# Reordering the GLU phase's operand splits, activation cuts and partial-product evacuations across the Scalar, Vector and GpSimd queues

A Trainium2 kernel in raw Bass, reviewed for correctness before it was run.

## The reference

~~~python
import math
import jax, jax.numpy as jnp
from jax import lax
import numpy as np
D_MODEL = 1024
BATCH = 1
SEQ = 512
DEPTH = 1
DEC_BATCH = 1
DEC_SEQ = 64
PAST_LEN = 512
CHUNK = 64
SSM_WIDTH = D_MODEL
SSM_GROUP = 16
SSM_GROUPS = SSM_WIDTH // SSM_GROUP
SSM_STATE = 64
N_HEADS = 16
HEAD_DIM = 64
N_KV_HEADS = 4
Q_PER_KV = N_HEADS // N_KV_HEADS
ATT_WIDTH = N_HEADS * HEAD_DIM
KV_WIDTH = N_KV_HEADS * HEAD_DIM
WINDOW = 128
WIN_CHUNKS = WINDOW // CHUNK
N_MEM = 256
X_HEADS = 4
X_HEAD_DIM = D_MODEL // X_HEADS
X_WIDTH = X_HEADS * X_HEAD_DIM
D_FF = 4 * D_MODEL
EPS = 1e-6
NEG_INF = -1e30
OFF_Q = SSM_WIDTH
OFF_K = OFF_Q + ATT_WIDTH
OFF_V = OFF_K + KV_WIDTH
OFF_GS = OFF_V + KV_WIDTH
OFF_GA = OFF_GS + D_MODEL
IN_WIDTH = OFF_GA + D_MODEL
kernel_name = "hybrid_s5_swa_streaming_step"
def rmsnorm(x, g):
    x32 = x.astype(jnp.float32)
    y = x32 * lax.rsqrt(jnp.mean(x32 * x32, axis=-1, keepdims=True) + EPS) * g.astype(jnp.float32)
    return y.astype(x.dtype)
def cmul(ar, ai, br, bi):
    return ar * br - ai * bi, ar * bi + ai * br
def alibi_slopes():
    h = jnp.arange(1, N_HEADS + 1, dtype=jnp.float32)
    return jnp.exp2(-8.0 * h / N_HEADS)
def ssm_discretize(a_re, a_im, log_dt, b_re, b_im):
    dt = jnp.exp(log_dt.astype(jnp.float32))[:, None]
    ar = a_re.astype(jnp.float32)
    ai = a_im.astype(jnp.float32)
    mag = jnp.exp(dt * ar)
    abar_re = mag * jnp.cos(dt * ai)
    abar_im = mag * jnp.sin(dt * ai)
    den = ar * ar + ai * ai
    nr = abar_re - 1.0
    ni = abar_im
    f_re = (nr * ar + ni * ai) / den
    f_im = (ni * ar - nr * ai) / den
    br = b_re.astype(jnp.float32)
    bi = b_im.astype(jnp.float32)
    bbar_re, bbar_im = cmul(f_re[..., None], f_im[..., None], br, bi)
    return abar_re, abar_im, bbar_re, bbar_im
def scan_combine(e1, e2):
    a1r, a1i, b1r, b1i = e1
    a2r, a2i, b2r, b2i = e2
    ar, ai = cmul(a2r, a2i, a1r, a1i)
    br, bi = cmul(a2r, a2i, b1r, b1i)
    return ar, ai, br + b2r, bi + b2i
def ssm_block(u, h_re, h_im, disc, c_re, c_im):
    abar_re, abar_im, bbar_re, bbar_im = disc
    bsz, length = u.shape[0], u.shape[1]
    ug = u.reshape(bsz, length, SSM_GROUPS, SSM_GROUP)
    bu_re = jnp.einsum('blgk,gpk->blgp', ug, bbar_re)
    bu_im = jnp.einsum('blgk,gpk->blgp', ug, bbar_im)
    ah_re, ah_im = cmul(abar_re, abar_im, h_re, h_im)
    bu_re = bu_re.at[:, 0].add(ah_re)
    bu_im = bu_im.at[:, 0].add(ah_im)
    a_re = jnp.broadcast_to(abar_re, bu_re.shape)
    a_im = jnp.broadcast_to(abar_im, bu_im.shape)
    _, _, s_re, s_im = lax.associative_scan(scan_combine, (a_re, a_im, bu_re, bu_im), axis=1)
    y = (jnp.einsum('blgp,gkp->blgk', s_re, c_re.astype(jnp.float32))
         - jnp.einsum('blgp,gkp->blgk', s_im, c_im.astype(jnp.float32)))
    return y.reshape(bsz, length, SSM_WIDTH), s_re[:, -1], s_im[:, -1]
def ssm_prompt(u, disc, c_re, c_im):
    bsz, length = u.shape[0], u.shape[1]
    n_chunks = length // CHUNK
    ub = u.reshape(bsz, n_chunks, CHUNK, SSM_WIDTH).transpose(1, 0, 2, 3)
    h0 = jnp.zeros((bsz, SSM_GROUPS, SSM_STATE), jnp.float32)
    def step(carry, u_blk):
        y_blk, hr, hi = ssm_block(u_blk, carry[0], carry[1], disc, c_re, c_im)
        return (hr, hi), y_blk
    (h_re, h_im), y = lax.scan(step, (h0, h0), ub)
    return y.transpose(1, 0, 2, 3).reshape(bsz, length, SSM_WIDTH), h_re, h_im
def band_attention(q, k, v, key_valid, sinks):
    nq, ns = q.shape[2], k.shape[2]
    scores = jnp.einsum('bnqkrd,bnskd->bnkrqs', q, k).astype(jnp.float32) * (HEAD_DIM ** -0.5)
    dist = jnp.abs(WINDOW + jnp.arange(nq)[:, None] - jnp.arange(ns)[None, :]).astype(jnp.float32)
    slopes = alibi_slopes().reshape(N_KV_HEADS, Q_PER_KV)[:, :, None, None]
    scores = scores - slopes * dist
    scores = jnp.where(key_valid[None, :, None, None, None, :], scores, NEG_INF)
    sink = sinks.astype(jnp.float32).reshape(N_KV_HEADS, Q_PER_KV)[:, :, None, None]
    m = jnp.maximum(jnp.max(scores, axis=-1, keepdims=True), sink)
    p = jnp.exp(scores - m)
    denom = jnp.sum(p, axis=-1, keepdims=True) + jnp.exp(sink - m)
    probs = (p / denom).astype(v.dtype)
    return jnp.einsum('bnkrqs,bnskd->bnqkrd', probs, v)
def swa_prompt(q, k, v, sinks):
    bsz, length = q.shape[0], q.shape[1]
    n_chunks = length // CHUNK
    qb = q.reshape(bsz, n_chunks, CHUNK, N_KV_HEADS, Q_PER_KV, HEAD_DIM)
    def band(t):
        tp = jnp.pad(t, ((0, 0), (WINDOW, 0), (0, 0), (0, 0)))
        blocks = tp.reshape(bsz, n_chunks + WIN_CHUNKS, CHUNK, N_KV_HEADS, HEAD_DIM)
        return jnp.concatenate([blocks[:, w:w + n_chunks] for w in range(WIN_CHUNKS + 1)], axis=2)
    key_pos = jnp.arange(n_chunks)[:, None] * CHUNK - WINDOW + jnp.arange(WINDOW + CHUNK)[None, :]
    out = band_attention(qb, band(k), band(v), key_pos >= 0, sinks)
    return out.reshape(bsz, length, ATT_WIDTH), k[:, -WINDOW:], v[:, -WINDOW:]
def swa_sample(q, k, v, cache_k, cache_v, sinks):
    bsz, nq = q.shape[0], q.shape[1]
    kk = jnp.concatenate([cache_k, k], axis=1)
    vv = jnp.concatenate([cache_v, v], axis=1)
    qb = q.reshape(bsz, 1, nq, N_KV_HEADS, Q_PER_KV, HEAD_DIM)
    valid = jnp.ones((1, WINDOW + nq), dtype=bool)
    out = band_attention(qb, kk[:, None], vv[:, None], valid, sinks)
    return out.reshape(bsz, nq, ATT_WIDTH), kk[:, -WINDOW:], vv[:, -WINDOW:]
def cross_attention(h, mk, mv, w_xq, w_xo):
    bsz, length = h.shape[0], h.shape[1]
    q = (h @ w_xq).reshape(bsz, length, X_HEADS, X_HEAD_DIM)
    s = jnp.einsum('blhd,bmhd->bhlm', q, mk).astype(jnp.float32) * (X_HEAD_DIM ** -0.5)
    p = jax.nn.softmax(s, axis=-1).astype(mv.dtype)
    o = jnp.einsum('bhlm,bmhd->blhd', p, mv).reshape(bsz, length, X_WIDTH)
    return o @ w_xo
def layer_forward(x, lp, mem_kv, ssm_h, win_kv):
    bsz, length = x.shape[0], x.shape[1]
    h = rmsnorm(x, lp['norm_mix_pre'])
    z = h @ lp['w_in']
    u, q, k, v, g_s, g_a = jnp.split(z, [OFF_Q, OFF_K, OFF_V, OFF_GS, OFF_GA], axis=-1)
    q = q.reshape(bsz, length, N_HEADS, HEAD_DIM)
    k = k.reshape(bsz, length, N_KV_HEADS, HEAD_DIM)
    v = v.reshape(bsz, length, N_KV_HEADS, HEAD_DIM)
    disc = ssm_discretize(lp['ssm_a_re'], lp['ssm_a_im'], lp['ssm_log_dt'], lp['ssm_b_re'], lp['ssm_b_im'])
    u32 = u.astype(jnp.float32)
    if ssm_h is None:
        y_ssm, h_re, h_im = ssm_prompt(u32, disc, lp['ssm_c_re'], lp['ssm_c_im'])
        att, win_k, win_v = swa_prompt(q, k, v, lp['attn_sinks'])
    else:
        y_ssm, h_re, h_im = ssm_block(u32, ssm_h[0], ssm_h[1], disc, lp['ssm_c_re'], lp['ssm_c_im'])
        att, win_k, win_v = swa_sample(q, k, v, win_kv[0], win_kv[1], lp['attn_sinks'])
    y_ssm = jax.nn.gelu(y_ssm + lp['ssm_d'].astype(jnp.float32) * u32)
    y_ssm = (y_ssm * jax.nn.sigmoid(y_ssm @ lp['w_glu'])).astype(x.dtype)
    mixed = jax.nn.sigmoid(g_s) * (y_ssm @ lp['p_ssm']) + jax.nn.sigmoid(g_a) * (att @ lp['p_att'])
    x = x + rmsnorm(mixed @ lp['w_out'], lp['norm_mix_post'])
    h = rmsnorm(x, lp['norm_x_pre'])
    x = x + rmsnorm(cross_attention(h, mem_kv[0], mem_kv[1], lp['w_xq'], lp['w_xo']), lp['norm_x_post'])
    h = rmsnorm(x, lp['norm_ff_pre'])
    x = x + rmsnorm(jnp.square(jax.nn.relu(h @ lp['w_ff1'])) @ lp['w_ff2'], lp['norm_ff_post'])
    return x, (win_k, win_v, h_re, h_im)
def setup_inputs(seed: int = 0) -> dict:
    key = jax.random.key(seed)
    ks = iter(jax.random.split(key, 48))
    f32 = jnp.float32
    def nrm(shape, scale):
        return jax.random.normal(next(ks), shape, f32) * scale
    def gain():
        return 1.0 + nrm((DEPTH, D_MODEL), 0.05)
    a_im = jnp.pi * jnp.arange(SSM_STATE, dtype=f32)
    return {
        'x_prompt': nrm((BATCH, SEQ, D_MODEL), 1.0),
        'x_sample': nrm((DEC_BATCH, DEC_SEQ, D_MODEL), 1.0),
        'mem_prompt': nrm((BATCH, N_MEM, D_MODEL), 1.0),
        'cache_win_k': nrm((DEPTH, DEC_BATCH, WINDOW, N_KV_HEADS, HEAD_DIM), 1.0),
        'cache_win_v': nrm((DEPTH, DEC_BATCH, WINDOW, N_KV_HEADS, HEAD_DIM), 1.0),
        'state_ssm_re': nrm((DEPTH, DEC_BATCH, SSM_GROUPS, SSM_STATE), 0.3),
        'state_ssm_im': nrm((DEPTH, DEC_BATCH, SSM_GROUPS, SSM_STATE), 0.3),
        'cache_mem_k': nrm((DEPTH, DEC_BATCH, N_MEM, X_HEADS, X_HEAD_DIM), 1.0),
        'cache_mem_v': nrm((DEPTH, DEC_BATCH, N_MEM, X_HEADS, X_HEAD_DIM), 1.0),
        'norm_mix_pre': gain(),
        'norm_mix_post': gain(),
        'w_in': nrm((DEPTH, D_MODEL, IN_WIDTH), D_MODEL ** -0.5),
        'ssm_a_re': -0.5 + nrm((DEPTH, SSM_GROUPS, SSM_STATE), 0.01),
        'ssm_a_im': a_im + nrm((DEPTH, SSM_GROUPS, SSM_STATE), 0.01),
        'ssm_log_dt': jax.random.uniform(next(ks), (DEPTH, SSM_GROUPS), f32, math.log(1e-3), math.log(1e-1)),
        'ssm_b_re': nrm((DEPTH, SSM_GROUPS, SSM_STATE, SSM_GROUP), (2 * SSM_GROUP) ** -0.5),
        'ssm_b_im': nrm((DEPTH, SSM_GROUPS, SSM_STATE, SSM_GROUP), (2 * SSM_GROUP) ** -0.5),
        'ssm_c_re': nrm((DEPTH, SSM_GROUPS, SSM_GROUP, SSM_STATE), SSM_STATE ** -0.5),
        'ssm_c_im': nrm((DEPTH, SSM_GROUPS, SSM_GROUP, SSM_STATE), SSM_STATE ** -0.5),
        'ssm_d': nrm((DEPTH, SSM_WIDTH), 1.0),
        'w_glu': nrm((DEPTH, SSM_WIDTH, SSM_WIDTH), SSM_WIDTH ** -0.5),
        'attn_sinks': nrm((DEPTH, N_HEADS), 0.5),
        'p_ssm': nrm((DEPTH, SSM_WIDTH, D_MODEL), SSM_WIDTH ** -0.5),
        'p_att': nrm((DEPTH, ATT_WIDTH, D_MODEL), ATT_WIDTH ** -0.5),
        'w_out': nrm((DEPTH, D_MODEL, D_MODEL), D_MODEL ** -0.5),
        'norm_x_pre': gain(),
        'norm_x_post': gain(),
        'norm_mem': gain(),
        'w_xq': nrm((DEPTH, D_MODEL, X_WIDTH), D_MODEL ** -0.5),
        'w_xk': nrm((DEPTH, D_MODEL, X_WIDTH), D_MODEL ** -0.5),
        'w_xv': nrm((DEPTH, D_MODEL, X_WIDTH), D_MODEL ** -0.5),
        'w_xo': nrm((DEPTH, X_WIDTH, D_MODEL), X_WIDTH ** -0.5),
        'norm_ff_pre': gain(),
        'norm_ff_post': gain(),
        'w_ff1': nrm((DEPTH, D_MODEL, D_FF), D_MODEL ** -0.5),
        'w_ff2': nrm((DEPTH, D_FF, D_MODEL), D_FF ** -0.5),
    }
def reference(x_prompt, x_sample, mem_prompt, cache_win_k, cache_win_v, state_ssm_re, state_ssm_im,
              cache_mem_k, cache_mem_v, norm_mix_pre, norm_mix_post, w_in, ssm_a_re, ssm_a_im, ssm_log_dt,
              ssm_b_re, ssm_b_im, ssm_c_re, ssm_c_im, ssm_d, w_glu, attn_sinks, p_ssm, p_att, w_out,
              norm_x_pre, norm_x_post, norm_mem, w_xq, w_xk, w_xv, w_xo, norm_ff_pre, norm_ff_post,
              w_ff1, w_ff2):
    params = dict(norm_mix_pre=norm_mix_pre, norm_mix_post=norm_mix_post, w_in=w_in,
                  ssm_a_re=ssm_a_re, ssm_a_im=ssm_a_im, ssm_log_dt=ssm_log_dt, ssm_b_re=ssm_b_re,
                  ssm_b_im=ssm_b_im, ssm_c_re=ssm_c_re, ssm_c_im=ssm_c_im, ssm_d=ssm_d, w_glu=w_glu,
                  attn_sinks=attn_sinks, p_ssm=p_ssm, p_att=p_att, w_out=w_out,
                  norm_x_pre=norm_x_pre, norm_x_post=norm_x_post, norm_mem=norm_mem,
                  w_xq=w_xq, w_xk=w_xk, w_xv=w_xv, w_xo=w_xo,
                  norm_ff_pre=norm_ff_pre, norm_ff_post=norm_ff_post, w_ff1=w_ff1, w_ff2=w_ff2)
    bp = mem_prompt.shape[0]
    xp, xs = x_prompt, x_sample
    wkp, wvp, srp, sip, mkp, mvp = [], [], [], [], [], []
    wks, wvs, srs, sis = [], [], [], []
    for l in range(DEPTH):
        lp = {name: arr[l] for name, arr in params.items()}
        mm = rmsnorm(mem_prompt, lp['norm_mem'])
        mk = (mm @ lp['w_xk']).reshape(bp, N_MEM, X_HEADS, X_HEAD_DIM)
        mv = (mm @ lp['w_xv']).reshape(bp, N_MEM, X_HEADS, X_HEAD_DIM)
        xp, (k_p, v_p, hr_p, hi_p) = layer_forward(xp, lp, (mk, mv), None, None)
        ssm_h = (state_ssm_re[l].astype(jnp.float32), state_ssm_im[l].astype(jnp.float32))
        xs, (k_s, v_s, hr_s, hi_s) = layer_forward(xs, lp, (cache_mem_k[l], cache_mem_v[l]), ssm_h,
                                                  (cache_win_k[l], cache_win_v[l]))
        wkp.append(k_p); wvp.append(v_p); srp.append(hr_p); sip.append(hi_p)
        mkp.append(mk); mvp.append(mv)
        wks.append(k_s); wvs.append(v_s); srs.append(hr_s); sis.append(hi_s)
    y_prompt, y_sample = xp, xs
    win_k_prompt = jnp.stack(wkp)
    win_v_prompt = jnp.stack(wvp)
    ssm_re_prompt = jnp.stack(srp)
    ssm_im_prompt = jnp.stack(sip)
    mem_k_prompt = jnp.stack(mkp)
    mem_v_prompt = jnp.stack(mvp)
    win_k_sample = jnp.stack(wks)
    win_v_sample = jnp.stack(wvs)
    ssm_re_sample = jnp.stack(srs)
    ssm_im_sample = jnp.stack(sis)
    return (y_prompt, y_sample, win_k_prompt, win_v_prompt, ssm_re_prompt, ssm_im_prompt,
            mem_k_prompt, mem_v_prompt, win_k_sample, win_v_sample, ssm_re_sample, ssm_im_sample)
_drawn_inputs = setup_inputs
def setup_inputs(seed=0):
    import zlib
    import numpy as np
    out = dict(_drawn_inputs(seed))
    spreads = {}
    factors = {'ssm_a_re': 54.385, 'attn_sinks': 6.217}
    for name, (base, spread) in spreads.items():
        noise = np.random.default_rng([zlib.crc32(name.encode()), seed]).standard_normal(out[name].shape)
        drawn = base * np.exp(spread * noise) if base else spread * noise
        out[name] = __import__('jax').numpy.asarray(drawn.astype(out[name].dtype))
    for name, factor in factors.items():
        out[name] = (out[name] * factor).astype(out[name].dtype)
    return out
~~~

## The kernel before

This version passed the check below.

Parts that the change does not touch are left out, as marked.

~~~python
import math
from contextlib import ExitStack
import concourse.bass as bass
from concourse import mybir
F32 = mybir.dt.float32
F32R = mybir.dt.float32r
I32 = mybir.dt.int32
ACT = mybir.ActivationFunctionType
ALU = mybir.AluOpType
AX = mybir.AxisListType
P = 128
D = 1024
KT = D // P
TP, TS = 512, 64
TT = TP + TS
HT = TT // 2
EPS = 1e-6
NMEM = 256
CH = 64
NKV, HD = 4, 64
KV = NKV * HD
PAIRS = 32
SB = 4
NB = TT // SB
NBP = TP // SB
PB = 4
MAGIC = 1.5 * 2.0 ** 23
TWO_PI = 2 * math.pi
# ... lines 29 to 31 left out
T_Z, T_PATT, T_GLU, T_PSSM, T_WOUT = 0, 36, 44, 52, 60
T_XK, T_XV, T_XQ, T_XO, T_FF = 68, 76, 84, 92, 100
QUARTERS = 4
T_END = T_FF + 16 * QUARTERS
AHEAD = 3
STEP_READY, PHASE_READY, TURNS_READY, FACTORS_READY = 1, 2, 3, 4
SSM_SLABS = {m: list(range(12 + 3 * m, 15 + 3 * m)) for m in range(8)}
G_MIX_PRE, G_MIX_POST, G_X_PRE, G_X_POST, G_MEM, G_FF_PRE, G_FF_POST, G_D = range(8)
VEC_ROWS = ("norm_mix_pre", "norm_mix_post", "norm_x_pre", "norm_x_post", "norm_mem", "norm_ff_pre", "norm_ff_post",
# ... lines 41 to 55 left out
def build(nc, a):
    ds = bass.ds
    ctx = ExitStack()
    with ctx:
        def at(off, name, shape, dt=F32):
            with ExitStack() as s:
                if off:
                    s.enter_context(nc.sbuf_tensor(f"below_{name}", [P, off // 4], F32))
                return s.enter_context(nc.sbuf_tensor(name, shape, dt))
# ... lines 65 to 106 left out
        sq = at(N0, "sq", [P, 2, TT])
        raw = at(N0 + 2 * TT * 4, "raw", [P, 2, TT])
        z = at(Z0, "z", [P, 20, TT])
        Q0 = Z0 + 8 * TT * 4
# ... lines 111 to 158 left out
        thl = at(N0 + 4 * TT * 4 + 1664, "thl", [P, 3, PAIRS])
        earg = raw
        sc = [at(A0 + b * 6144, f"sc{b}", [P, 8, 192]) for b in range(2)]
        kx = at(S0 + 42016, "kx", [P, 2, TT])
# ... lines 163 to 245 left out
        gp = ctx.enter_context(nc.psum_tensor("gp", [P, 4, 512], F32))
        sp_ = ctx.enter_context(nc.psum_tensor("sp", [P, 4, 512], F32))
        gates = nc.dram_tensor("gates_scratch", (16, P, TT), F32).ap()
        u_away = nc.dram_tensor("u_scratch", (8, P, TT), F32).ap()
        t_away = nc.dram_tensor("t_scratch", (8, P, CH), F32).ap()
        y_away = nc.dram_tensor("y_scratch", (8, P, TT), F32).ap()
        x2_away = nc.dram_tensor("x2_scratch", (P, 4, D), F32).ap()
# ... lines 253 to 265 left out
        def sem(name):
            return ctx.enter_context(nc.semaphore(name))
# ... lines 268 to 291 left out
        in_l = sem("in_l")
        raw_ready = sem("raw_ready")
        const_ready = sem("const_ready")
        ones_ready = sem("ones_ready")
# ... lines 296 to 412 left out
        UNITS = ("h", 0, 1, 2, 3)
        FF2_BANK = ({"h": gp[:, 0, :], 0: sp_[:, 0, :], 1: sp_[:, 1, :], 2: sp_[:, 2, :], 3: sp_[:, 3, :]},
                    {"h": gp[:, 0, :], 0: gp[:, 1, :], 1: gp[:, 2, :], 2: gp[:, 3, :], 3: sp_[:, 0, :]})
        ROWS = (0, 1, "h", 2, 3)
        FIRST_HALF = {"h": gp[:, 0, :], 0: gp[:, 1, :], 1: gp[:, 2, :], 2: gp[:, 3, :], 3: sp_[:, 0, :]}
        OUT_BANK = ((FIRST_HALF, {0: sp_[:, 1, :], 1: sp_[:, 2, :], "h": sp_[:, 3, :], 2: gp[:, 2, :], 3: gp[:, 3, :]}),
                    (FIRST_HALF, {0: sp_[:, 1, :], 1: sp_[:, 2, :], "h": sp_[:, 3, :], 2: gp[:, 0, :], 3: gp[:, 1, :]}))
        T_OUT = (T_WOUT, T_XO)
        TURN_BANK = (sp_[:, 2:4], sp_[:, 2:4], sp_[:, 2:4], gp[:, 0:2])
        MIX_BANK = (gp[:, 0:2], sp_[:, 2:4], sp_[:, 0:2], sp_[:, 2:4])
        KV_BANK = [[gp[:, 2 * (n % 2) + m, :] for m in range(2)] for n in range(4)]
        FIRST = (gp[:, 2], gp[:, 3], gp[:, 0], gp[:, 1])
        SECOND = (sp_[:, 2], sp_[:, 3], sp_[:, 0], sp_[:, 1])
        PATT_BANK = [(gp[:, j, 0:256], sp_[:, j, 0:320]) for j in range(4)] + \
                    [(gp[:, 2 * (j % 2), 0:256], gp[:, 2 * (j % 2) + 1, 0:320]) for j in range(4)]
        ROW_BANKS = ({0: sp_[:, 0:2], 1: sp_[:, 0:2], "h": sp_[:, 2:4], 2: sp_[:, 0:2], 3: sp_[:, 2:4]},
                     {0: sp_[:, 0:2], 1: sp_[:, 2:4], "h": sp_[:, 0:2], 2: sp_[:, 2:4], 3: sp_[:, 0:2]})
        FF1_PAIR = (None, None, None, None, "g1", "g0", "s", "g1")
        PAIR = {"g0": gp[:, 0:2], "g1": gp[:, 2:4], "s": sp_[:, 2:4]}
# ... lines 432 to 441 left out
        PRODUCTS = ("RA0", "RA1", "T2", "T1", "T3", "RB1", "T4")
        OPERANDS = ("RA", "T2", "T1", "T3", "RB1", "T4")
# ... lines 444 to 455 left out
        def glu_comb_at(n, name):
            return 4 * n + ("T3", "T2", "T1", "T4").index(name) + 1
        def glu_raw(n):
            return tuple(wraw[raw_slot(T_GLU + 2 + 2 * n + e)] for e in range(2))
        def glu_place(n, name):
            return {"RA": (2, 0, 8), "T1": (0, 0, 4), "T3": (0, 4, 8), "T2": (3, 0, 4), "RB1": (1, 0, 4),
                    "T4": (3 if n % 2 else 1, 4, 8)}[name]
        def glu_place_free(n, name):
            if name == "T4":
                return (g_count(T_GLU + 2), g_count(T_GLU), glu_product_at(0, "T4"))[n]
            if n == 0:
                return g_count(T_GLU + {"RA": -1, "T2": 0, "T1": 1, "T3": 1, "RB1": 2}[name])
            return glu_product_at(n - 1, "RA1" if name == "RA" else name)
        def glu_source(n, name):
            ra, rb = glu_raw(n)
            if name == "RA":
                return ra[:]
            if name in ("RB1", "T1"):
                return rb[:, 4:8, :] if name == "RB1" else rb[:, 0:4, :]
            return zcomb[:, ("T3", "T2", "T4").index(name), :].rearrange("p (k c) -> p k c", k=4)
        def glu_kept_at(n, name):
            return kept, 3 * n + ("p1", "p16", "p5").index(name) + 1
        def glu_join_at(n, name):
            return joined, 3 * n + ("12", "21", "11").index(name) + 1
        def in_order(k):
# ... lines 481 to 489 left out
        def comb_at(q, p, name):
            return 12 + 4 * (4 * (q - 1) + p) + ("T3", "T2", "T1", "T4").index(name) + 1
        def pair_raw(p):
            return (wraw[3], wraw[4]) if p % 2 else (wraw[0], wraw[1])
        def operand_place(p, name):
            return {"RA": (0, 0, 8), "T1": (2, 0, 4), "T3": (2, 4, 8), "T2": (1, 0, 4), "RB1": (3, 0, 4),
                    "T4": (3 if p % 2 else 1, 4, 8)}[name]
        def operand_source(p, name):
            if name == "RA":
                return pair_raw(p)[0][:]
            if name == "RB1":
                return pair_raw(p)[1][:, 4:8, :]
            return comb[:, ("T1", "T3", "T2", "T4").index(name), :].rearrange("p (k c) -> p k c", k=4)
        PAIR_BANK = ((sp_[:, 1, 0:HT], sp_[:, 2, 0:HT], sp_[:, 3, 0:HT]),
                     (gp[:, 1, 0:HT], gp[:, 0, 0:HT], gp[:, 2, 0:HT]))
# ... lines 505 to 534 left out
        N_RAW = 16
        SUMS = 4
        ACT_BEFORE = {T_Z: 0, T_PATT: 36, T_GLU: 36, T_PSSM: 41, T_XK: 41, T_XQ: 49}
        DVE_BEFORE = {T_Z: 0, T_PATT: 0, T_GLU: 8, T_PSSM: 8, T_WOUT: 16, T_XK: 16, T_XQ: 16, T_XO: 24, T_FF: 24}
# ... lines 539 to 733 left out
        def _(pool):
# ... lines 735 to 817 left out
            pool.wait_ge(evac_act, 20)
            pool.wait_ge(h_ready, 7)
            for half in range(2):
                there = slice(64 - 64 * half, 128 - 64 * half)
                g.tensor_copy(kx[64 * half:64 * half + 64], z[there, 16:18, :]).then_inc(kx_ready, 1)
                pool.wait_ge(kx_ready, half + 1)
            pool.wait_ge(gemm_done, T_PATT)
            for par in range(2):
                last = g.memset(sc[1][:, par::2, 64 * par:64 * par + 64], -1e30)
            last.then_inc(sc_cleared, 1)
            pool.wait_ge(va_cp, 2)
            for half in range(2):
                there = slice(64 - 64 * half, 128 - 64 * half)
                g.tensor_copy(ksx[64 * half:64 * half + 64], ks[there]).then_inc(kx_ready, 1)
                pool.wait_ge(kx_ready, half + 3)
            for n in range(9):
                pool.wait_ge(rden_ready, n + 1)
                if n:
                    pool.wait_ge(inv_ps, n)
                g.tensor_copy(rdenx[:], rden[:, n % 2, :].unsqueeze(2).broadcast_to([P, 8, HD])).then_inc(rdenx_ready, 1)
            def glu_combine(n):
                ra, rb = glu_raw(n)
                def free(name):
                    if n:
                        pool.wait_ge(wl_done, glu_operand_at(n - 1, name))
                for e in range(2):
                    t = T_GLU + 2 + 2 * n + e
                    pool.wait_ge(w_loaded[raw_slot(t)], 16 * raw_uses(t))
                free("T3")
                g.tensor_tensor(glu_source(n, "T3"), rb[:, 4:8, :], rb[:, 0:4, :], ALU.add).then_inc(comb_ready, 1)
                free("T2")
                pool.wait_ge(comb_ready, glu_comb_at(n, "T3"))
                g.tensor_tensor(glu_source(n, "T2"), glu_source(n, "T3"), ra[:, 0:4, :], ALU.add).then_inc(comb_ready, 1)
                g.tensor_tensor(rb[:, 0:4, :], rb[:, 0:4, :], ra[:, 0:4, :], ALU.add).then_inc(comb_ready, 1)
                free("T4")
                pool.wait_ge(comb_ready, glu_comb_at(n, "T2"))
                g.tensor_tensor(glu_source(n, "T4"), glu_source(n, "T2"), ra[:, 4:8, :], ALU.add).then_inc(comb_ready, 1)
            for n in range(3):
                glu_combine(n)
            pool.wait_ge(x2_stored, 16)
            pool.wait_ge(xnr_ready, 10)
            def combine(q, p):
                ra, rb = pair_raw(p)
                t = T_FF + 16 * q + 2 * p
                def free(name):
                    if p:
                        pool.wait_ge(wl_done, operand_at(q, p - 1, name))
                    elif q > 1:
                        pool.wait_ge(wl_done, operand_at(q - 1, 3, name))
                def block(name):
                    return operand_source(p, name)
                for e in range(2):
                    pool.wait_ge(w_loaded[raw_slot(t + e)], 16 * raw_uses(t + e))
                free("T3")
                g.tensor_tensor(block("T3"), rb[:, 4:8, :], rb[:, 0:4, :], ALU.add).then_inc(comb_ready, 1)
                free("T2")
                pool.wait_ge(comb_ready, comb_at(q, p, "T3"))
                g.tensor_tensor(block("T2"), block("T3"), ra[:, 0:4, :], ALU.add).then_inc(comb_ready, 1)
                free("T1")
                g.tensor_tensor(block("T1"), rb[:, 0:4, :], ra[:, 0:4, :], ALU.add).then_inc(comb_ready, 1)
                free("T4")
                pool.wait_ge(comb_ready, comb_at(q, p, "T2"))
                g.tensor_tensor(block("T4"), block("T2"), ra[:, 4:8, :], ALU.add).then_inc(comb_ready, 1)
            for q in range(1, QUARTERS):
                for p in range(4):
                    combine(q, p)
            def gain(u, c):
                if c == 0:
                    pool.wait_ge(ssq_ready, u + 1)
                else:
                    pool.wait_ge(ff2_evac, 37 + u)
                g.tensor_tensor(o_tile(u, c), o_tile(u, 0) if c == 0 else s_tile(u), gff[:, 512 * c:512 * c + 512], ALU.mult) \
                 .then_inc(gained, 1)
            pool.wait_ge(gff_loaded, 16)
            for c in range(2):
                for u in range(4 - c):
                    gain(u, c)
# ... lines 895 to 899 left out
        def _(act):
# ... lines 901 to 952 left out
            def cut_h(dst, src):
                n_raw[0] += 1
                act.wait_ge(raw_ready, n_raw[0])
                s_.activation(dst, src, ACT.Copy).then_inc(in_h, 1)
            def evac_z(t, j):
# ... lines 958 to 1190 left out
            def gate_sig(n):
                act.wait_ge(gate_loaded[n % 2], 16 * (n // 2 + 1))
                if n >= 2:
                    act.wait_ge(evac_dve, n - 1)
                s_.activation(gsig[:, n % 2], gate[:, n % 2], ACT.Sigmoid).then_inc(gsig_ready, 1)
            def glu_operand_h(n, name):
                if name in ("RA", "RB1"):
                    t = T_GLU + 2 + 2 * n + (name == "RB1")
                    act.wait_ge(w_loaded[raw_slot(t)], 16 * raw_uses(t))
# ... lines 1200 to 1204 left out
            def glu_keep(n, name):
                product, dst, bank, use = {"p1": ("RA0", p_1, 0, "12"), "p16": ("T2", p_16, 0, "11"),
                                           "p5": ("T1", p_5, 2, "21")}[name]
                act.wait_ge(gemm_done, glu_product_at(n, product))
                if n:
                    act.wait_ge(*glu_join_at(n - 1, use))
                s_.activation(dst[:], PAIR_BANK[n % 2][bank], ACT.Copy).then_inc(kept, 1)
            def z_sum_h(name):
# ... lines 1213 to 1220 left out
                    act.wait_ge(suml_done, 3)
                dst = zsH[name] if name == "S3" else zsH[name][:]
                s_.activation(dst, zsum[name][:], ACT.Copy).then_inc(sumh_done, 1)
            def glu_sigmoid(j):
                act.wait_ge(gemm_done, g_count(T_GLU + j + 1))
                s_.activation(halves(raw[:, j % 2]), result(j), ACT.Sigmoid).then_inc(evac_act, 1)
            def glu_cut_h(j):
                cut_h(aH[:, j, :], sq[:, j % 2])
            for j in range(8):
                if 1 <= j < 7:
                    split_h(T_PATT + j + AHEAD, j + AHEAD)
                if j == 7:
                    glu_operand_h(0, "RA")
                if j == 0:
                    gate_sig(0)
                    act.wait_ge(y_loaded, 16 * 64)
                    for k in range(KT - 1):
                        s_.activation(z[:, k, :], z[:, k, :], ACT.Gelu_apprx_tanh)
                    seq(s_.activation(z[:, KT - 1, :], z[:, KT - 1, :], ACT.Gelu_apprx_tanh))
                s_.activation(bH[:, j, :].rearrange("p (c s) -> p c s", s=SB), by_time(z[:, j, :]), ACT.Copy).then_inc(in_h, 1)
                if j:
                    gate_sig(j)
            z_sum_h("S2")
            glu_operand_h(0, "T2")
            z_sum_h("S1")
            glu_sigmoid(0)
            glu_operand_h(0, "T1")
            glu_operand_h(0, "T3")
            glu_cut_h(0)
            glu_sigmoid(1)
            z_sum_h("S3")
            for n in range(3):
                glu_keep(n, "p1")
                if n == 0:
                    glu_operand_h(0, "RB1")
                    glu_operand_h(0, "T4")
                    z_sum_h("S4")
                else:
                    glu_cut_h(2 * n + 1)
                    glu_cut_h(2 * n)
                    if n < 2:
                        glu_operand_h(n + 1, "RA")
                    else:
                        split_h(T_PSSM, 0)
                glu_keep(n, "p16")
                act.wait_ge(*glu_join_at(n, "12"))
                s_.activation(raw[:, 0, 0:HT], raw[:, 0, 0:HT], ACT.Sigmoid)
                if n == 1:
                    glu_operand_h(2, "T2")
                glu_keep(n, "p5")
                if n == 0:
                    glu_operand_h(1, "RA")
                    glu_operand_h(1, "T2")
                    glu_cut_h(1)
                if n < 2:
                    for name in ("T1", "T3", "RB1"):
                        glu_operand_h(n + 1, name)
                else:
                    split_h(T_PSSM + 1, 1)
                    split_h(T_PSSM + 2, 2)
                act.wait_ge(*glu_join_at(n, "11"))
                s_.activation(raw[:, 1], raw[:, 1], ACT.Sigmoid).then_inc(evac_act, 1)
                act.wait_ge(gemm_done, glu_product_at(n, "T4"))
                s_.activation(raw[:, 0, HT:TT], PAIR_BANK[n % 2][0], ACT.Sigmoid).then_inc(out22_done, 1)
                if n < 2:
                    glu_operand_h(n + 1, "T4")
            glu_cut_h(7)
            glu_cut_h(6)
            gate_sig(8)
            gate_sig(9)
            for j in range(8):
                split_h(T_PSSM + j + AHEAD, j + AHEAD)
                if 1 <= j < 7:
                    gate_sig(9 + j)
                cut_h(uH[:, j, 0:TT], raw[:, j % 2])
            def mem_norm(i):
                act.wait_ge(mem_loaded[i], 16)
                seq(s_.activation(memn[i][:], memr[i][:], ACT.Square, accum_out=memss[:, i:i + 1]))
                s_.activation(memss[:, 2 + i:3 + i], memss[:, i:i + 1], ACT.Sqrt, bias=eps[:, 0:1], scale=1.0 / D) \
                  .then_inc(mn_ready, 1)
            def mem_cut(i):
                act.wait_ge(mm_ps, i + 1)
                for k in range(KT):
                    last = s_.activation(mmH[:, k, i * P:(i + 1) * P], sp_[:, 2 + k // 4, (k % 4) * P:(k % 4 + 1) * P],
                                         ACT.Copy, scale=gains[:, 8 * G_MEM + k:8 * G_MEM + k + 1])
                last.then_inc(mmh_done, 1)
            def square_out(g, c, u, n):
                act.wait_ge(*out_done(g, c, u))
                src = out_tile(g, c, u)
                done, i = ((ss0_ready, 0), (ss1_ready, 1))[c]
                s_.activation(ndump[g][0:src.shape[0], 0:512], src, ACT.Square, accum_out=stat(i, u)).then_inc(done, 1)
                act.wait_ge(done, 5 * g + n)
            def out_root(g, u, n):
                square_out(g, 1, u, n)
                s_.activation(stat(3, u), stat(1, u), ACT.Sqrt, bias=stat(2, u), scale=1.0 / D).then_inc(r3_ready, 1)
            def x2_root(g, u, n):
                act.wait_ge(x2_ready, 5 * g + n)
                rows = row_tokens(u)[1]
                s_.activation(ndump[g][0:rows], x_row(u), ACT.Square, accum_out=stat(5, u)).then_inc(ss4_ready, 1)
                act.wait_ge(ss4_ready, 5 * g + n)
                s_.activation(stat(6, u), stat(5, u), ACT.Sqrt, bias=eps[0:rows, 0:1], scale=1.0 / D).then_inc(r4_ready, 1)
            def rows_h(g, u, n):
                act.wait_ge(rows_ps, 5 * g + n)
                t0, rows = row_tokens(u)
# ... lines 1325 to 1482 left out
            def operand_h(q, p, name):
                if name in ("RA", "RB1"):
                    t = T_FF + 16 * q + 2 * p + (name == "RB1")
                    act.wait_ge(w_loaded[raw_slot(t)], 16 * raw_uses(t))
# ... lines 1487 to 1492 left out
                elif p:
                    act.wait_ge(gemm_done, product_at(q, p - 1, "RA1" if name == "RA" else name))
                else:
                    act.wait_ge(gemm_done, g_count(T_FF + 16 * q - {"RA": 3, "T2": 2, "T4": 2, "T1": 1, "T3": 1, "RB1": 0}[name]))
                i, k0, k1 = operand_place(p, name)
                s_.activation(wH2[i][:, k0:k1, :], operand_source(p, name), ACT.Copy).then_inc(wh_done, 1)
            def keep(q, p, name):
                product, dst, bank, use = {"p1": ("RA0", p_1, 0, "12"), "p16": ("T2", p_16, 0, "11"),
                                           "p5": ("T1", p_5, 2, "21")}[name]
                act.wait_ge(gemm_done, product_at(q, p, product))
                if 4 * q + p > 4:
                    act.wait_ge(joined, join_at(q, p, use)[1] - 3)
                s_.activation(dst[:], PAIR_BANK[p % 2][bank], ACT.Copy).then_inc(kept, 1)
            def out_22(q, p):
                act.wait_ge(gemm_done, product_at(q, p, "T4"))
                s_.activation(raw[:, 0, HT:TT], PAIR_BANK[p % 2][0], ACT.Relu).then_inc(out22_done, 1)
            def pair_square(q, p, e):
                n = 8 * q + 2 * p + 2 - e
# ... lines 1511 to 1513 left out
                else:
                    act.wait_ge(*join_at(q, p, "12"))
                    act.wait_ge(*last_at(q, p))
                r = raw[:, 1] if e else raw[:, 0, 0:HT]
                seq(s_.activation(r, r, ACT.Relu))
                act.wait_ge(in_l, IN_FF + n - 2)
                s_.activation(sq[:, e], raw[:, e], ACT.Square).then_inc(raw_ready, 1)
                act.wait_ge(raw_ready, N_RAW + n)
                s_.activation(fH[:, 2 * p + e, 0:TT], sq[:, e], ACT.Copy).then_inc(in_h, 1)
            def sum_h(i):
                act.wait_ge(sum_ready, SUMS + max(i, 2))
                if i == 1:
                    act.wait_ge(gemm_done, g_count(T_FF + 8))
                src = (sq, raw, stmp, raw)[i - 1]
                dst = bH[:, 0:4, HT:TT] if i == 1 else sumH[(0, 1, 0, 2)[i - 1]][:]
                s_.activation(dst, four(src), ACT.Copy).then_inc(sumh_done, 1)
            for q in range(QUARTERS):
                for p in range(4 if q else 0):
# ... lines 1532 to 1539 left out
                    if p < 3:
                        operand_h(q, p + 1, "RA")
                    else:
                        split_h(T_FF + 16 * q + 8, 0)
# ... lines 1544 to 1549 left out
                    if p < 3:
                        for name in ("T1", "T3", "RB1", "T4"):
                            operand_h(q, p + 1, name)
                    else:
# ... lines 1554 to 1558 left out
                for j in range(0 if q else 8):
# ... lines 1560 to 1563 left out
                    act.wait_ge(in_l, IN_FF + 8 * q + j - 1)
                    s_.activation(sq[:, j % 2], raw[:, j % 2], ACT.Square).then_inc(raw_ready, 1)
                    act.wait_ge(raw_ready, N_RAW + 8 * q + j + 1)
                    s_.activation(fH[:, j, 0:TT], sq[:, j % 2], ACT.Copy).then_inc(in_h, 1)
                for j in range(8):
# ... lines 1569 to 1587 left out
        def _(dve):
# ... lines 1589 to 1853 left out
            for k in range(KT):
                cut_l(late(aL, k), late_slab(k), late(aH, k))
            def glu_operand_l(n, name):
                dve.wait_ge(wh_done, glu_operand_at(n, name))
                i, k0, k1 = glu_place(n, name)
# ... lines 1859 to 1867 left out
            for j in range(8):
                if 1 <= j < 7:
                    split_l(T_PATT + j + AHEAD, j + AHEAD)
                if j == 7:
                    glu_operand_l(0, "RA")
                natural = "p (c s) -> p c s"
                if j:
# ... lines 1875 to 1888 left out
            def glu_gated(j):
                n = (j - 2) // 2
                if j < 2:
                    dve.wait_ge(evac_act, ACT_BEFORE[T_GLU] + j + 1)
                elif j % 2:
                    dve.wait_ge(evac_act, ACT_BEFORE[T_GLU] + 2 + n + 1)
                else:
                    dve.wait_ge(out22_done, n + 1)
                dve.wait_ge(in_l, n_in[0])
                v.tensor_tensor(sq[:, j % 2].rearrange(natural, s=SB), raw[:, j % 2].rearrange(natural, s=SB), by_time(z[:, j, :]),
                                ALU.mult).then_inc(raw_ready, 1)
            def glu_cut_l(j):
                cut_l(aL[:, j, :], sq[:, j % 2], aH[:, j, :])
            def glu_out_12(n):
                dve.wait_ge(*glu_kept_at(n, "p1"))
                dve.wait_ge(gemm_done, glu_product_at(n, "RA1"))
                dve.wait_ge(raw_ready, 2 * n + (2 if n else 1))
                v.tensor_tensor(raw[:, 0, 0:HT], PAIR_BANK[n % 2][1], p_1[:], ALU.add).then_inc(joined, 1)
            def glu_out_21(n):
                dve.wait_ge(*glu_kept_at(n, "p5"))
                dve.wait_ge(gemm_done, glu_product_at(n, "T3"))
                dve.wait_ge(raw_ready, 2 * n + 2)
                v.tensor_tensor(raw[:, 1, HT:TT], p_5[:], PAIR_BANK[n % 2][0], ALU.subtract).then_inc(joined, 1)
            def glu_out_11(n):
                dve.wait_ge(*glu_kept_at(n, "p16"))
                dve.wait_ge(gemm_done, glu_product_at(n, "RB1"))
                v.tensor_tensor(raw[:, 1, 0:HT], PAIR_BANK[n % 2][2], p_16[:], ALU.subtract).then_inc(joined, 1)
            z_sum_l("S2")
            glu_operand_l(0, "T2")
            z_sum_l("S1")
            glu_gated(0)
            glu_operand_l(0, "T1")
            glu_operand_l(0, "T3")
            glu_cut_l(0)
            z_sum_l("S3")
            for n in range(3):
                if n:
                    glu_gated(2 * n + 1)
                    glu_gated(2 * n)
                    glu_operand_l(n, "T4")
                glu_out_12(n)
                if n == 0:
                    glu_operand_l(0, "RB1")
                    z_sum_l("S4")
                    glu_operand_l(0, "T4")
                    glu_gated(1)
                else:
                    glu_cut_l(2 * n + 1)
                    glu_cut_l(2 * n)
                    if n < 2:
                        for name in ("RA", "T2", "T1"):
                            glu_operand_l(n + 1, name)
                    else:
                        split_l(T_PSSM, 0)
                glu_out_21(n)
                if n == 0:
                    glu_operand_l(1, "RA")
                    glu_operand_l(1, "T2")
                elif n == 1:
                    glu_operand_l(2, "T3")
                else:
                    split_l(T_PSSM + 1, 1)
                glu_out_11(n)
                if n == 0:
                    glu_cut_l(1)
                    glu_operand_l(1, "T1")
                    glu_operand_l(1, "T3")
                if n < 2:
                    glu_operand_l(n + 1, "RB1")
            glu_gated(7)
            glu_gated(6)
            split_l(T_PSSM + 2, 2)
            glu_cut_l(7)
            glu_cut_l(6)
            for j in range(8):
                split_l(T_PSSM + j + AHEAD, j + AHEAD)
                dve.wait_ge(gsig_ready, 8 + j + 1)
                dve.wait_ge(gemm_done, g_count(T_PSSM + j + 1))
                v.tensor_tensor(halves(sq[:, j % 2]), result(j), halves(gsig[:, j % 2]), ALU.mult).then_inc(evac_dve, 1)
                dve.wait_ge(evac_dve, 8 + j + 1)
                dve.wait_ge(in_l, n_in[0])
                v.tensor_tensor(raw[:, j % 2], sq[:, j % 2], m1[:, j, :], ALU.add).then_inc(raw_ready, 1)
                n_in[0] += 1
                dve.wait_ge(in_h, n_in[0])
                v.tensor_tensor(uH[:, j, TT:TT + TS], raw[:, j % 2, TP:TT], uH[:, j, TP:TT], ALU.subtract)
                v.tensor_tensor(uL[:, j, :], raw[:, j % 2, 0:TP], uH[:, j, 0:TP], ALU.subtract).then_inc(in_l, 1)
            def mem_scale(i):
                dve.wait_ge(mn_ready, i + 1)
                seq(v.reciprocal(memss[:, 4 + i:5 + i], memss[:, 2 + i:3 + i]))
                v.tensor_scalar(memn[i][:], memr[i][:], memss[:, 4 + i:5 + i], None, ALU.mult).then_inc(memr_used, 1)
            def mem_cut(i):
                dve.wait_ge(mmh_done, i + 1)
                for k in range(KT):
                    c = slice(i * P, (i + 1) * P)
                    last = v.scalar_tensor_tensor(mmL[:, k, c], sp_[:, 2 + k // 4, (k % 4) * P:(k % 4 + 1) * P],
                                                  gains[:, 8 * G_MEM + k:8 * G_MEM + k + 1], mmH[:, k, c],
                                                  ALU.mult, ALU.subtract)
                last.then_inc(mml_done, 1)
            def out_gain(g, c, u):
                if c == 0:
                    dve.wait_ge(ss0_ready, 5 * g + (5 if u == "h" else u + 1))
                else:
                    dve.wait_ge(ss1_ready, 5 * g + ROWS.index(u) + 1)
                src = out_tile(g, c, u)
                v.tensor_tensor(o_row(g, u)[:, 512 * c:512 * c + 512], src, (g1, g3)[g][0:src.shape[0], 512 * c:512 * c + 512], ALU.mult) \
                 .then_inc(og_ready, 1)
            def half_sum(g, c):
# ... lines 1996 to 2203 left out
            def out_12(q, p):
                dve.wait_ge(*kept_at(q, p, "p1"))
                dve.wait_ge(gemm_done, product_at(q, p, "RA1"))
                dve.wait_ge(raw_ready, N_RAW + 8 * q + 2 * p)
                v.tensor_tensor(raw[:, 0, 0:HT], PAIR_BANK[p % 2][1], p_1[:], ALU.add).then_inc(joined, 1)
            def out_21(q, p):
                dve.wait_ge(*kept_at(q, p, "p5"))
                dve.wait_ge(gemm_done, product_at(q, p, "T3"))
                v.tensor_tensor(raw[:, 1, HT:TT], p_5[:], PAIR_BANK[p % 2][0], ALU.subtract).then_inc(joined, 1)
            def out_11(q, p):
                dve.wait_ge(*kept_at(q, p, "p16"))
                dve.wait_ge(gemm_done, product_at(q, p, "RB1"))
                v.tensor_tensor(raw[:, 1, 0:HT], PAIR_BANK[p % 2][2], p_16[:], ALU.subtract).then_inc(joined, 1)
            def a_block(m, k, low):
                return (bL if low else bH)[:, 4 * k:4 * k + 4, HT * m:HT * m + HT]
            def form_sums(step):
                s1r, s3r = four(sq), four(raw)
                if step == 0:
                    dve.wait_ge(in_l, IN_FF + 8)
# ... lines 2223 to 2249 left out
            for q in range(QUARTERS):
                for p in range(4 if q else 0):
# ... lines 2252 to 2257 left out
                    if p < 3:
                        operand_l(q, p + 1, "RA")
                    else:
                        split_l(T_FF + 16 * q + 8, 0)
                    out_12(q, p)
                    if p < 3:
                        operand_l(q, p + 1, "T2")
                        operand_l(q, p + 1, "T1")
                    else:
                        split_l(T_FF + 16 * q + 9, 1)
# ... lines 2268 to 2279 left out
                for j in range(0 if q else 8):
                    t = T_FF + 16 * q + j
                    dve.wait_ge(gemm_done, g_count(t + 1))
                    if j >= 2:
                        dve.wait_ge(raw_ready, N_RAW + 8 * q + j - 1)
                    if q == 0 and j < 4:
                        v.tensor_scalar(raw[:, j % 2, 0:256], FIRST[j][:, 0:256], 0.0, None, ALU.max)
                        v.tensor_scalar(raw[:, j % 2, 256:TT], SECOND[j][:, 0:320], 0.0, None, ALU.max).then_inc(evac_dve, 1)
                    else:
                        v.tensor_scalar(halves(raw[:, j % 2]), pair(j), 0.0, None, ALU.max).then_inc(evac_dve, 1)
                    if q or j:
                        split_l(t + AHEAD, j + AHEAD)
# ... lines 2292 to 2315 left out
        def _(pe):
# ... lines 2317 to 2452 left out
            MIXED, SAME = ((1, 0), (0, 1)), ((0, 0), (1, 1))
# ... lines 2454 to 2660 left out
            def glu_free(n):
                pe.wait_ge(*glu_join_at(n, "11"))
                pe.wait_ge(out22_done, n + 1)
            def glu_products(n):
                lower, upper = slice(0, HT), slice(HT, TT)
                left = {"RA0": (bH, bL, 0, lower), "RA1": (bH, bL, 4, lower), "T2": (zsH["S2"], zsL["S2"], 0, lower),
                        "T1": (zsH["S1"], zsL["S1"], 0, lower), "T3": (bH, bL, 0, upper),
                        "RB1": (zsH["S4"], zsL["S4"], 0, lower), "T4": (bH, bL, 4, upper)}
                bank = dict(zip(PRODUCTS, (PAIR_BANK[n % 2][i] for i in (0, 1, 0, 2, 0, 2, 0))))
                for name in PRODUCTS:
                    operand = {"RA0": "RA", "RA1": "RA"}.get(name, name)
                    pe.wait_ge(wl_done, glu_operand_at(n, operand))
                    if n == 0 and name in ("T2", "T1", "T3", "RB1"):
                        pe.wait_ge(suml_done, {"T2": 1, "T1": 2, "T3": 3, "RB1": 4}[name])
                    if name == "T2":
                        pe.wait_ge(*glu_kept_at(n, "p1"))
# ... lines 2677 to 2680 left out
                    if name == "T4":
                        pe.wait_ge(*glu_join_at(n, "21"))
                    i, k0, _ = glu_place(n, operand)
                    k0 += 4 * (name == "RA1")
                    yH, yL, kk, c = left[name]
                    for k in range(4):
                        for w, y in ((wH[i], yH), (wH[i], yL), (wL[i], yH)):
                            last = mm(bank[name], w[:, k0 + k, :], y[:, kk + k, c],
                                      start=(name in ("RA0", "RA1", "T1") and k == 0 and w is wH[i] and y is yH),
                                      stop=(k == 3 and w is wL[i]), skip_group_check=True)
                    last.then_inc(gemm_done, 1)
# ... lines 2692 to 2955 left out
            EV = DVE_BEFORE[T_FF]
# ... lines 2957 to 2972 left out
            def pair_products(q, p):
                lower = slice(0, HT)
                upper = slice(HT, TT)
                left = {"RA0": ((bH, bL), 0, lower), "RA1": ((bH, bL), 4, lower), "T4": ((bH, bL), 4, upper),
                        "T1": ((bH, bL), 0, upper), "T2": ((sumH[0], sumL[0]), 0, lower), "T3": ((sumH[1], sumL[1]), 0, lower),
                        "RB1": ((sumH[2], sumL[2]), 0, lower)}
                bank = dict(zip(PRODUCTS, (PAIR_BANK[p % 2][i] for i in (0, 1, 0, 2, 0, 2, 0))))
                for name in PRODUCTS:
                    operand = {"RA0": "RA", "RA1": "RA"}.get(name, name)
                    pe.wait_ge(wl_done, operand_at(q, p, operand))
                    if name == "T2":
# ... lines 2984 to 2993 left out
                    for k in range(4):
                        for w, y in ((wH2[i], yH), (wH2[i], yL), (wL2[i], yH)):
                            last = mm(bank[name], w[:, k0 + k, :], y[:, kk + k, c],
                                      start=(name in ("RA0", "RA1", "T1") and k == 0 and w is wH2[i] and y is yH),
                                      stop=(k == 3 and w is wL2[i]), skip_group_check=True)
                    last.then_inc(gemm_done, 1)
# ... lines 3000 to 3057 left out
_INS = ["x_prompt", "x_sample", "mem_prompt", "cache_win_k", "cache_win_v", "state_ssm_re", "state_ssm_im",
# ... lines 3059 to 3062 left out
_OUTS = [("y_prompt", (1, 512, 1024)), ("y_sample", (1, 64, 1024)), ("win_k_prompt", (1, 1, 128, 4, 64)),
# ... lines 3064 to 3067 left out
def kernel(**inputs):
# ... lines 3069 to 3073 left out
    for name in _INS:
        arr = np.ascontiguousarray(inputs[name])
        arrays[f"in_{name}"] = arr
        aps[name] = nc.dram_tensor(f"in_{name}", arr.shape, mybir.dt.from_np(arr.dtype), kind="ExternalInput").ap()
    for name, shape in _OUTS:
        aps[name] = nc.dram_tensor(f"out_{name}", shape, F32, kind="ExternalOutput").ap()
# ... lines 3080 to 3083 left out
~~~

## The change

The seven-product GLU stage keeps its arithmetic but reorders three engine queues around the TensorE product stream. ScalarE copies `p16` and `p5` out of PSUM sooner, and interleaves the cuts of the previous pair between those copies. VectorE forms `glu_out_12` and `glu_out_21` sooner, and splits each `T4` operand inside the trip that uses it. GpSimd holds back its third weight combination until VectorE has finished the two gating multiplies of the first pair, so the two engines do not compete for SBUF there.

~~~diff
--- before.py
+++ after.py
@@ -852,8 +852,10 @@
                 free("T4")
                 pool.wait_ge(comb_ready, glu_comb_at(n, "T2"))
                 g.tensor_tensor(glu_source(n, "T4"), glu_source(n, "T2"), ra[:, 4:8, :], ALU.add).then_inc(comb_ready, 1)
             for n in range(3):
+                if n == 2:
+                    pool.wait_ge(raw_ready, 4)
                 glu_combine(n)
             pool.wait_ge(x2_stored, 16)
             pool.wait_ge(xnr_ready, 10)
             def combine(q, p):
@@ -1255,23 +1257,26 @@
                     glu_operand_h(0, "RB1")
                     glu_operand_h(0, "T4")
                     z_sum_h("S4")
                 else:
-                    glu_cut_h(2 * n + 1)
-                    glu_cut_h(2 * n)
+                    glu_operand_h(n, "T4")
                     if n < 2:
                         glu_operand_h(n + 1, "RA")
                     else:
                         split_h(T_PSSM, 0)
                 glu_keep(n, "p16")
-                act.wait_ge(*glu_join_at(n, "12"))
-                s_.activation(raw[:, 0, 0:HT], raw[:, 0, 0:HT], ACT.Sigmoid)
-                if n == 1:
-                    glu_operand_h(2, "T2")
+                if n:
+                    glu_cut_h(2 * n + 1)
                 glu_keep(n, "p5")
                 if n == 0:
                     glu_operand_h(1, "RA")
-                    glu_operand_h(1, "T2")
+                else:
+                    glu_cut_h(2 * n)
+                act.wait_ge(*glu_join_at(n, "12"))
+                s_.activation(raw[:, 0, 0:HT], raw[:, 0, 0:HT], ACT.Sigmoid)
+                if n < 2:
+                    glu_operand_h(n + 1, "T2")
+                if n == 0:
                     glu_cut_h(1)
                 if n < 2:
                     for name in ("T1", "T3", "RB1"):
                         glu_operand_h(n + 1, name)
@@ -1281,10 +1286,8 @@
                 act.wait_ge(*glu_join_at(n, "11"))
                 s_.activation(raw[:, 1], raw[:, 1], ACT.Sigmoid).then_inc(evac_act, 1)
                 act.wait_ge(gemm_done, glu_product_at(n, "T4"))
                 s_.activation(raw[:, 0, HT:TT], PAIR_BANK[n % 2][0], ACT.Sigmoid).then_inc(out22_done, 1)
-                if n < 2:
-                    glu_operand_h(n + 1, "T4")
             glu_cut_h(7)
             glu_cut_h(6)
             gate_sig(8)
             gate_sig(9)
@@ -1924,38 +1927,37 @@
             for n in range(3):
                 if n:
                     glu_gated(2 * n + 1)
                     glu_gated(2 * n)
-                    glu_operand_l(n, "T4")
                 glu_out_12(n)
                 if n == 0:
                     glu_operand_l(0, "RB1")
                     z_sum_l("S4")
                     glu_operand_l(0, "T4")
                     glu_gated(1)
                 else:
-                    glu_cut_l(2 * n + 1)
-                    glu_cut_l(2 * n)
+                    glu_operand_l(n, "T4")
                     if n < 2:
-                        for name in ("RA", "T2", "T1"):
-                            glu_operand_l(n + 1, name)
+                        glu_operand_l(n + 1, "RA")
                     else:
                         split_l(T_PSSM, 0)
+                    glu_cut_l(2 * n + 1)
                 glu_out_21(n)
                 if n == 0:
                     glu_operand_l(1, "RA")
                     glu_operand_l(1, "T2")
                 elif n == 1:
-                    glu_operand_l(2, "T3")
+                    glu_cut_l(2)
+                    glu_operand_l(2, "T2")
                 else:
+                    glu_cut_l(4)
                     split_l(T_PSSM + 1, 1)
                 glu_out_11(n)
                 if n == 0:
                     glu_cut_l(1)
-                    glu_operand_l(1, "T1")
-                    glu_operand_l(1, "T3")
                 if n < 2:
-                    glu_operand_l(n + 1, "RB1")
+                    for name in ("T1", "T3", "RB1"):
+                        glu_operand_l(n + 1, name)
             glu_gated(7)
             glu_gated(6)
             split_l(T_PSSM + 2, 2)
             glu_cut_l(7)
~~~

## The check

The check is the build for the chip, then a run in the instruction-level simulator with its race detector on. The run must end, and the outputs must be finite and agree with the reference within bounds. The ways it can end:

A. it passes
B. a data race: two accesses to the same memory (SBUF, PSUM or DRAM) that nothing orders, a PSUM bank conflict among them
C. a semaphore race: a wait that different increments can meet, or an increment or clear that is not ordered with a wait and can change what the wait sees
D. deadlock or hang: instructions wait on each other for ever, whether the build finds the cycle, the simulator stops, or the run times out
E. NaN or inf turns up in an output or on the way
F. wrong values: finite, but they differ from the reference by more than the check allows
G. a read of memory that was never written or still holds another tile's data, or an access out of bounds
H. the build refuses the kernel: no space, an operand or instruction that the hardware rules do not allow, or a check of the builder such as low-precision accumulation
I. the chip stops the program with an error

## The review, before the run

The PE queue is untouched. The risk is in counter order, waits that could close a cycle, and orderings that used to follow from queue position.

**`wh_done` / `wl_done`.** Consumers use `glu_operand_at`. Its body is not shown, but `OPERANDS` and the old queues give RA, T2, T1, T3, RB1, T4 per n.
- New ScalarE order: RA0 T2 T1 T3 RB1 T4 | RA1 T2 T1 T3 RB1, then T4(1) after `glu_keep(1, "p1")`, RA(2), T2(2) T1 T3 RB1, T4(2), `split_h(T_PSSM, 0)`.
- VectorE gives the same sequence. `operand_l(2,"T2")` sits after `glu_cut_l(2)`, and T1, T3, RB1 follow `glu_out_11(1)`.
- Every count keeps its meaning.

**`raw_ready`, `in_h`, `in_l`.** Gating runs 0,1,3,2,5,4,7,6. Both cut sequences run in that order, so the running `n_raw` and `n_in` match. The next write of `sq` waits `in_l, n_in[0]`, after both readers.

**`kept` and `joined`.** The orders p1, p16, p5 and 12, 21, 11 are unchanged. Each `glu_keep` still waits for the previous reader of its buffer through `glu_join_at(n - 1, use)`.

**New Pool wait.** `pool.wait_ge(raw_ready, 4)` needs `glu_gated(2)`, hence `out22_done` 1. That needs T4(0) and operands of n = 0 and 1, whose combinations are earlier on Pool. Nothing before the fourth gating multiply uses `glu_combine(2)`. `N_RAW = 16` is eight GLU plus eight PSSM increments, so the base is zero and only VectorE makes the first four. Per the Trainium skill's SBUF page, two-input VectorE work contends with GpSimd reads, so this looks like a performance wait.

**Cycles, n = 0.** ScalarE takes p16, p5 and RA(1), then waits for join 12(0). That join needs only kept p1, RA1(0) and `raw_ready` 1. `glu_out_11(0)` follows `operand_l(1,"T2")`; ScalarE supplies T2(1) before it waits for join 11.

**Cycles, n = 1.**
- `glu_out_12(1)` needs kept p1, which ScalarE issues first. T4(1) and RA(2) on VectorE follow their ScalarE halves.
- `glu_cut_l(3)` needs `cut_h(3)`, which follows keep p16. That needs T2(1), whose operand is already split.
- `glu_out_21(1)` needs keep p5 and T3(1), neither behind join 12.
- T2(2) waits for Pool's T2(2), behind `raw_ready` 4 and `wl_done` (1,T2), both earlier. Pool's T4(2) waits for `wl_done` (1,T4), right after `glu_out_12(1)`. RB1(2) waits for RB1(1), which needs only p5 and its operand.

**Cycles, n = 2.** `split_h(T_PSSM, 0)` remains between keep p1 and keep p16, and +1, +2 remain between keep p5 and join 11. Their slot-free conditions are hidden, but their order against the evacuations is the old one.

**Weight slots.** T4 alternates slots 1 and 3, upper half. T4(1) waits `g_count(T_GLU)` and T4(2) waits product T4(0). T2(2) uses the lower half of slot 3 while T4(1) may read the upper. Pool's reuse of `zcomb` still waits on VectorE's split.

**`raw`.** ScalarE's sigmoid of `raw[:, 0, 0:HT]` can now overlap `glu_out_21`, which writes `raw[:, 1, HT:TT]`. The two are disjoint. `glu_out_12(n)` still waits for gated reads through `raw_ready` 1, 4, 6. The sigmoid has no increment, but a later ScalarE increment of `out22_done` precedes the gated read, as before.

**PSUM.** `keep p5` can now run beside `glu_out_12`: indices 2 and 1 of `PAIR_BANK`, different banks, so the PSUM page's same-bank collision rule is not met. Start flags and PE waits are unchanged.

**Numerics, shapes, dtypes.** No operand, dtype or accumulation order changes.

**Least trust.** The hidden raw-slot loads and `split_h` waits, if one relies on a `joined`, `in_l` or `evac_act` count implying an operand split that has now moved. No shown wait does. The new Pool wait is second.

A 88%, B 4%, C 1%, D 4%, E 0.5%, F 1.5%, G 0.5%, H 0.4%, I 0.1%.

Forecast: A

## The result

The version passed the check. It also gave the right result on a Trainium2 chip.

## Which parts matter

Each of these was run through the same check:

- the change without its part at lines 856 to 856 (from `glu_combine(n)`) of the kernel before: passed the check
- the change without its part at lines 1259 to 1269 (from `glu_cut_h(2 * n + 1)`) of the kernel before: failed with a data race ("RaceCondition: Single-core race (core 0) / READ(raw) without proper synchronization with prior op WRITE(raw) which is Activation instruction #590, but this READ is only synchronized with Activation instructions through #585. / Prior Instruction I-2152 : ACT Activation wait:S[joined]>=1 out=[dt.float32@raw_set:[[1152, 128], [1, 288]]] in=[dt.float32@raw_set:[[1152, 128], [1, 288]], 0, 1, 0] func=ActivationFunctionType.Sigmoid ")
- the change without its part at lines 1273 to 1273 (from `glu_operand_h(1, "T2")`) of the kernel before: deadlocked ("DeadlockException: Deadlock detected! / simulate(): machine quiescent with 9 timeline(s) still parked — deadlock: /   core 0 I-1001: parked on SemWait { wait: SyncWait { sync_type: semaphore, id: 237, ant_name: Some("x2_stored"), wait_mode: sem_ge_imm, wait_value: Some(16), wait_reg: None }, receive_overhead_ns: 8 }")

## Why

The version holds because both splitting queues still issue operands in one common order. In addition, each shown wait that moved down still has a producer that does not sit behind it in the other queue.

**Operand counts.** `wh_done` and `wl_done` are read by position through `glu_operand_at`, whose body is left out. Counted over the loop and the calls before it, ScalarE issues:
- RA, T2, T1, T3, RB1, T4 for n = 0
- RA, T2, T1, T3, RB1 for n = 1, with T4 of n = 1 in trip 1 after `glu_keep(n, "p1")`
- RA, T2, T1, T3, RB1 for n = 2, with T4 in trip 2

VectorE issues the same list. A swap in only one queue would let a consumer pass its count on the wrong operand (not run).

**Waits around join 12.** In trip 0 ScalarE waits for `glu_join_at(n, "12")` before it issues T2 of n = 1, as it did before the change. On VectorE, `glu_out_12(0)` stands before `glu_operand_l(1, "T2")`, so the join does not sit behind the operand it gates. Putting that operand ahead of `glu_out_12(0)` would close a cycle (not run). In trip 1 the waits of `glu_out_21(1)` itself are for p5, product T3 and `raw_ready`. ScalarE copies p5 before its join wait.

**Cuts and `sq`.** Gating and both cut sequences run 0, 1, 3, 2, 5, 4, 7, 6, so the running counts agree. `glu_gated` reuses `sq` only after `dve.wait_ge(in_l, n_in[0])`.

**`raw`.** The sigmoid of `raw[:, 0, 0:HT]` has no increment of its own. Its reader, `glu_gated(2n + 2)`, waits for `out22_done`, which a later ScalarE instruction of the same trip raises. The detector accepted this.

**The new Pool wait.** `pool.wait_ge(raw_ready, 4)` is not needed for this check, since the run without it passed. Its producer, the fourth gating multiply, uses nothing from `glu_combine(2)`.

**The part at old 1259 to 1269.** With the old text kept there and the later part applied, each trip waits for join 12 and runs the sigmoid twice. Counting one activation per operand copy, #585 is keep p1 of trip 0. Then come RB1, T4, the S4 copy, keep p16, and the first sigmoid as #590. The wait `S[joined]>=1` in the message fits trip 0. The second sigmoid is the likely reader: its join wait orders it only behind keep p1, not behind the first sigmoid's write. One activation per `glu_operand_h` is assumed, since part of that body is left out.

**The part at old 1273.** With the old line kept, the join wait, the sigmoid, `glu_cut_h(2 * n)` and ScalarE's T2 of n = 2 all disappear.
- VectorE's trip 1 has `glu_out_21(1)`, `glu_cut_l(2)`, T2 of n = 2, then `glu_out_11(1)`.
- ScalarE's trip 1 has cut 3, p5, T1, T3 and RB1 of n = 2, then the wait for join 11.

The likely stop is `glu_cut_l(2)`, waiting for a fourth cut that ScalarE has not issued, with ScalarE waiting for `glu_out_11(1)` behind it. The body of `cut_l` is left out. The reported wait on `x2_stored` fits Pool's wait after its three combinations, far downstream.

**Not settled.** Both failures come from half-applied edits, so neither shows a near miss in the shipped order. The VectorE parts and the T4 move were not removed on their own. The hidden raw-slot loads and `split_h` waits are covered only by the pass and the chip run.

## On a chip

The check counts a PSUM bank conflict that nothing orders as a data race, and the Trainium skill's PSUM page says that two engines overlapping on one bank and quadrant raise an error and can return wrong data. Here the shown waits and the distinct `PAIR_BANK` banks argue against that, and the version also gave the right result on a Trainium2 chip.

## The review in hindsight

The forecast was right. The deciding step was listing both operand sequences over all three trips and concluding "Every count keeps its meaning", followed by placing each moved wait against its producer in the other queue. That covered two ways such a reorder can go wrong: counters read by position and cycles between queues.

The reading of the new Pool wait, "this looks like a performance wait", agrees with the run that left it out and passed, so far as correctness goes. No run measured speed.

The remark that the sigmoid "has no increment, but a later ScalarE increment of `out22_done` precedes the gated read" named the ordering that matters for `raw`. The race in one partial version fits the same point: a second ScalarE sigmoid there waited on no such later increment.

The place it trusted least, the hidden slot loads and `split_h` waits, was not tested separately.

## What to carry to other kernels

When work is reordered across several engine queues, write out each queue's sequence over every trip and compare the orders behind every counter that is read by position. Then place each moved wait against its producer in the other queue. Apply the edit whole: here one partial version raced and another deadlocked, and the wait named in the deadlock message appears to lie far downstream of the missing step. On ScalarE or VectorE, do not count on queue order alone for a read after a write by the same engine.
